# A change to a kernel

A Trainium2 kernel in Tile. Each change is traced through the code before it is run; then its result is given, and at the end why.

## The reference

~~~python
import numpy as np
def setup_inputs():
    B, S, D = 8, 2048, 2048
    return {
        "x": np.random.randn(B, S, D).astype(np.float32),
        "w": np.random.randn(D, D).astype(np.float32),
    }
def reference(x, w):
    cs = np.cumsum(x, axis=1)
    diff = cs - np.concatenate([np.zeros((cs.shape[0], 1, cs.shape[2]), dtype=np.float32), cs[:, :-1, :]], axis=1)
    return np.matmul(diff, w).astype(np.float32)
import numpy as _np_drawn
_drawn = setup_inputs
def setup_inputs():
    _np_drawn.random.seed(236103818)
    return _drawn()
~~~

## The kernel

This version passes the check below.

~~~python
from contextlib import ExitStack
import concourse.bass as bass
import concourse.tile as tile
from concourse import bass_isa, bass_utils, mybir
from concourse._compat import with_exitstack
from concourse.bass import ds, ts
from concourse.masks import make_identity
@with_exitstack
def kernel_body(
    ctx: ExitStack,
    tc: tile.TileContext,
    x: bass.AP,
    w: bass.AP,
    out: bass.AP,
):
    nc = tc.nc
    P = 128
    B, S, D = x.shape
    M = B * S
    K = D
    N = D
    KO = K // P
    KH = KO // 2
    NH = N // 2
    NB = 512
    f16 = mybir.dt.float16
    bf16 = mybir.dt.bfloat16
    f32 = mybir.dt.float32
    ADD = mybir.AluOpType.add
    SUB = mybir.AluOpType.subtract
    MUL = mybir.AluOpType.mult
    MAX = mybir.AluOpType.max
    AX = mybir.AxisListType
    COPY = mybir.ActivationFunctionType.Copy
    ABS = mybir.ActivationFunctionType.Abs
    TOP = 4096.0
    ROW = 16000.0
    TINY = 1e-30
    EARLY = 3
    PLAIN = EARLY + 1
    KQ = KO // 4
    x2 = x.rearrange("b s d -> (b s) d")
    out2 = out.rearrange("b s d -> (b s) d")
    const = ctx.enter_context(tc.tile_pool(name="const", bufs=1))
    W = [const.tile([P, 4 * NH], f32, name=f"W{k}") for k in range(KH)]
    whole = [t.rearrange("p (a h n) -> p a h n", a=2, h=2) for t in W]
    pieces = [
        t.bitcast(f16).rearrange("p (i n j c) -> p i j n c", i=4, j=2, c=NB) for t in W
    ]
    B11, T1, B12, T2, B21, T3, B22, T4 = (
        [p[:, i // 2, i % 2] for p in pieces] for i in range(8)
    )
    wmax = const.tile([P, 2 * KO], f32, name="wmax")
    wred = const.tile([P, 1], f32, name="wred")
    uw = const.tile([P, 1], f32, name="uw")
    uinv = const.tile([P, 1], f32, name="uinv")
    fin = ctx.enter_context(tc.tile_pool(name="fin", bufs=2))
    small = ctx.enter_context(tc.tile_pool(name="small", bufs=3))
    xhpool = ctx.enter_context(tc.tile_pool(name="xh", bufs=2))
    xtpool = ctx.enter_context(tc.tile_pool(name="xT", bufs=2))
    psum = ctx.enter_context(tc.tile_pool(name="ps", bufs=1, space=bass.MemoryType.PSUM))
    def bring(t0, count):
        xf = [fin.tile([P, K], f32, name="fin") for _ in range(count)]
        for r in range(count):
            nc.sync.dma_start(xf[r], x2[ds((t0 + r) * P, P), :])
        return xf
    def prepare(xf):
        m = small.tile([P, 2], f32, name="m")
        sx = small.tile([P, 2], f32, name="sx")
        xT = xtpool.tile([P, 2, KO, P], f16, name="xT")
        for r in range(len(xf)):
            mr, sr = m[:, r : r + 1], sx[:, r : r + 1]
            xh = xhpool.tile([P, K], f16, name="xh")
            nc.scalar.activation(xh, xf[r], ABS, accum_out=mr)
            nc.vector.tensor_scalar(mr, mr, TINY, 1.0 / ROW, MAX, MUL)
            nc.vector.reciprocal(sr, mr)
            nc.scalar.activation(xh, xf[r], COPY, scale=sr)
            nc.sync.dma_start_transpose(xT[:, r], xh)
        return m, xT
    def unscale(m, count):
        u = small.tile([P, 2], f32, name="u")
        nc.vector.tensor_scalar(u[:, :count], m[:, :count], uw, None, MUL)
        return u
    with tc.tile_pool(name="ring", bufs=7) as ring, tc.tile_pool(
        name="o", bufs=3
    ) as opool, tc.tile_pool(name="first", bufs=1) as first:
        eye = first.tile([P, P], f32, name="eye")
        make_identity(nc, eye)
        xP = first.tile([P, EARLY, KO, P], bf16, name="xP")
        def resting(q, r):
            return whole[KH - 1 - q][:, r // 2, 1, ds(r % 2 * NB, NB)]
        def load_x(q):
            for r in range(EARLY):
                nc.sync.dma_start(
                    resting(q, r), x2[ds(r * P, P), ds(q * KQ * P, KQ * P)]
                )
        def turn(t, xf, i):
            v = psum.tile([P, NB], f32, name=f"V{i % 2}")
            for kk in range(KQ):
                at = ds(kk * P, P)
                nc.tensor.transpose(v[:, at], xf[:, at], eye)
            t = t.rearrange("p k m -> p (k m)")
            if i % 2 == 0:
                nc.scalar.copy(t, v)
            else:
                nc.vector.tensor_copy(t, v)
        def turn_x(q):
            for r in range(EARLY):
                turn(xP[:, r, ds(q * KQ, KQ), :], resting(q, r), q * EARLY + r)
        wb = {}
        def fetch(h, ko):
            wt = whole[ko % KH][:, ko // KH, h, :]
            nc.sync.dma_start(wt, w[ds(ko * P, P), ds(h * NH, NH)])
        def taken(h, ko):
            wt = whole[ko % KH][:, ko // KH, h, :]
            i = h * KO + ko
            b = wb[h, ko] = ring.tile([P, NH], bf16, name="wb")
            nc.scalar.copy(b, wt)
            nc.vector.tensor_reduce(
                wmax[:, i : i + 1], wt, AX.X, MAX, apply_absolute_value=True
            )
        def plain(h, r, ko):
            for n in range(NH // NB):
                nc.tensor.matmul(
                    ps[r][:, ds(n * NB, NB)],
                    xP[:, r, ko, :],
                    wb[h, ko][:, ds(n * NB, NB)],
                    start=(ko == 0),
                    stop=(ko == KO - 1),
                )
        def put(c, rows, columns):
            nc.gpsimd.dma_start(out2[rows, columns], c)
        def plain_out(h, r):
            c = opool.tile([P, NH], f32, name="o")
            if r % 2 == 0:
                nc.scalar.copy(c, ps[r])
            else:
                nc.vector.tensor_copy(c, ps[r])
            done.append((c, ds(r * P, P), ds(h * NH, NH)))
        load_x(0)
        done = []
        for h in range(2):
            ps = [psum.tile([P, NH], f32, name=n) for n in ("X", "Y", "Z")]
            for ko in range(KO - KQ):
                if h == 0 and ko % KQ == 2:
                    load_x(ko // KQ + 1)
                fetch(h, ko)
                if h == 0 and ko % KQ == 0 and ko == 0:
                    turn_x(0)
                taken(h, ko)
                for r in range(EARLY):
                    plain(h, r, ko)
                if h == 0 and ko % KQ == 2:
                    turn_x(ko // KQ + 1)
            if h == 1:
                late = bring(EARLY, 1)
            for ko in range(KO - KQ, KO):
                fetch(h, ko)
            for ko in range(KO - KQ, KO):
                taken(h, ko)
            if h == 1:
                late_x = xtpool.tile([P, 2, KO, P], bf16, name="xT")[:, 0]
                for q in range(4):
                    turn(late_x[:, ds(q * KQ, KQ), :], late[0][:, ds(q * NB, NB)], q)
                nc.vector.tensor_reduce(wred, wmax, AX.X, MAX)
                last = nc.gpsimd.partition_all_reduce(uw, wred, P, bass_isa.ReduceOp.max)
                nc.vector.tensor_scalar(uw, uw, TINY, 1.0 / TOP, MAX, MUL)
                nc.vector.reciprocal(uinv, uw)
                with tc.issue_after(last.ins):
                    for c, rows, columns in done:
                        put(c, rows, columns)
                done = []
            for r in range(EARLY):
                for ko in range(KO - KQ, KO):
                    plain(h, r, ko)
                plain_out(h, r)
        for c, rows, columns in done:
            put(c, rows, columns)
        def block(dst, a, h, k, engine):
            src = whole[k][:, a, h, :].rearrange("p (n c) -> p n c", c=NB)
            if engine is nc.vector:
                nc.vector.tensor_scalar(dst[k], src, uinv, None, MUL)
            else:
                nc.scalar.activation(dst[k], src, COPY, scale=uinv)
        def less(dst, p, q):
            for k in range(KH):
                nc.vector.tensor_tensor(dst[k], p[k], q[k], SUB)
        for k in range(KH):
            block(B11, 0, 0, k, nc.vector if k % 4 == 3 else nc.scalar)
            block(B12, 0, 1, k, nc.vector)
        ready = prepare(bring(PLAIN, 2))
        for k in range(KH):
            block(B21, 1, 0, k, nc.vector)
            block(B22, 1, 1, k, nc.scalar)
        V = [psum.tile([P, NB], f32, name=f"V{n}") for n in range(2)]
        X = psum.tile([P, NH], f32, name="X")
        for a in range(2):
            for h in range(2):
                for k in range(KH):
                    for n in range(NH // NB):
                        nc.tensor.matmul(
                            X[:, ds(n * NB, NB)] if h else V[n],
                            late_x[:, a * KH + k, :],
                            ((B11, B12), (B21, B22))[a][h][k][:, n, :],
                            start=(a == 0 and k == 0),
                            stop=(a == 1 and k == KH - 1),
                        )
        rows = ds(EARLY * P, P)
        for n in range(2):
            c = opool.tile([P, NH], f32, name="o")
            nc.scalar.activation(c[:, :NB], V[n], COPY, scale=uw)
            put(c[:, :NB], rows, ds(n * NB, NB))
        c = opool.tile([P, NH], f32, name="o")
        nc.scalar.activation(c, X, COPY, scale=uw)
        put(c, rows, ds(NH, NH))
        less(T1, B12, B11)
        less(T2, B22, T1)
        less(T3, B22, B12)
        less(T4, B21, T2)
    class Part:
        def __init__(self, ap):
            self.all = ap
        def __getitem__(self, k):
            return self.all[:, k // 4, ds(k % 4 * P, P)]
    cpool = ctx.enter_context(tc.tile_pool(name="C", bufs=1))
    dpool = ctx.enter_context(tc.tile_pool(name="D", bufs=2))
    def product(ps, a, b, first):
        for k in range(KH):
            for n in range(NH // NB):
                nc.tensor.matmul(
                    ps[:, ds(n * NB, NB)],
                    a[k],
                    b[k][:, n, :],
                    start=(first and k == 0),
                    stop=(k == KH - 1),
                    skip_group_check=True,
                )
    for t0 in range(PLAIN, M // P, 2):
        m, xT = ready if t0 == PLAIN else prepare(bring(t0, 2))
        u = unscale(m, 2)
        x0, x1 = xT[:, 0], xT[:, 1]
        u0, u1 = u[:, 0:1], u[:, 1:2]
        A11, A12, A21, A22 = (
            Part(t[:, ds(h * KH, KH), :].rearrange("p (n k) m -> p n (k m)", n=2))
            for t in (x0, x1)
            for h in range(2)
        )
        at = KH // 2 * (t0 // 2 % 2)
        S1, S2, S3, S4 = (Part(B12[at + i]) for i in range(4))
        nc.vector.tensor_tensor(S1.all, A21.all, A22.all, ADD)
        nc.vector.tensor_tensor(S2.all, S1.all, A11.all, SUB)
        nc.vector.tensor_tensor(S3.all, A11.all, A21.all, SUB)
        nc.vector.tensor_tensor(S4.all, A12.all, S2.all, SUB)
        X = psum.tile([P, NH], f32, name="X")
        Y = psum.tile([P, NH], f32, name="Y")
        Z = psum.tile([P, NH], f32, name="Z")
        C11, C12, C22 = (
            cpool.tile([P, NH], f32, name=n) for n in ("C11", "C12", "C22")
        )
        C21 = dpool.tile([P, NH], f32, name="C21")
        def add(dst, ps, scale, other):
            nc.vector.scalar_tensor_tensor(dst, ps, scale, other, MUL, ADD)
        r0, r1 = ds(t0 * P, P), ds((t0 + 1) * P, P)
        product(X, A11, B11, True)
        nc.scalar.activation(C12, X, COPY, scale=u0)
        nc.scalar.activation(C21, X, COPY, scale=u1)
        product(Z, S1, T1, True)
        add(C22, Z, u1, C21)
        product(Y, S2, T2, True)
        add(C12, Y, u0, C12)
        product(Z, S4, B22, False)
        add(C12, Z, u0, C12)
        nc.sync.dma_start(out2[r0, NH:], C12)
        product(Y, S3, T3, False)
        add(C22, Y, u1, C22)
        nc.sync.dma_start(out2[r1, NH:], C22)
        product(X, A12, B21, False)
        nc.scalar.activation(C11, X, COPY, scale=u0)
        nc.sync.dma_start(out2[r0, :NH], C11)
        product(Y, A22, T4, False)
        add(C21, Y, u1, C21)
        nc.sync.dma_start(out2[r1, :NH], C21)
_INS = ['x', 'w']
_OUTS = [((8, 2048, 2048), 'float32')]
def kernel(**inputs):
    import numpy as _np
    import concourse.bacc as _bacc
    import concourse.tile as _tile
    from concourse import mybir as _mybir
    from concourse.bass_utils import run_bass_kernel_spmd as _run
    nc = _bacc.Bacc("TRN2", target_bir_lowering=False, num_devices=1)
    arrays, args = {}, []
    for name in _INS:
        a = _np.ascontiguousarray(inputs[name])
        if a.dtype.kind in "iu":
            a = a.astype(_np.int64)
        arrays[f"in_{name}_dram"] = a
        args.append(nc.dram_tensor(f"in_{name}_dram", a.shape, _mybir.dt.from_np(a.dtype), kind="ExternalInput").ap())
    for i, (shape, dtype) in enumerate(_OUTS):
        dt = _mybir.dt.from_np(_np.dtype(dtype))
        args.append(nc.dram_tensor(f"out_{i}_dram", shape, dt, kind="ExternalOutput").ap())
    with _tile.TileContext(nc) as tc:
        kernel_body(tc, *args)
    r = _run(nc, [arrays], core_ids=[0])
    got = tuple(r.results[0][f"out_{i}_dram"] for i in range(len(_OUTS)))
    return got[0]
~~~

## The check

Each version is built for the chip and then run in the instruction-level simulator with its race detector on. The run must end, and the outputs must be finite and agree with the reference within bounds. A version can fail by a data race, a semaphore race, a deadlock, NaN or inf, wrong values, a read of memory that it has not written, or a refusal by the build. The simulator fills memory that was never written with NaN and refuses most reads of bytes that still belong to an earlier tile. Tile gives a tile its slot at its first write; tiles of one tag take their slots in the order in which the code first writes them, while other ready work may be reordered; a deadlock over slots is found when the kernel is built.

## Change 1, to the kernel above

~~~diff
--- before.py
+++ after.py
@@ -33,8 +33,8 @@
     AX = mybir.AxisListType
     COPY = mybir.ActivationFunctionType.Copy
     ABS = mybir.ActivationFunctionType.Abs
-    TOP = 4096.0
-    ROW = 16000.0
+    TOP = 2048.0
+    ROW = 4000.0
     TINY = 1e-30
     EARLY = 3
     PLAIN = EARLY + 1
@@ -55,35 +55,39 @@
     uw = const.tile([P, 1], f32, name="uw")
     uinv = const.tile([P, 1], f32, name="uinv")
     fin = ctx.enter_context(tc.tile_pool(name="fin", bufs=2))
-    small = ctx.enter_context(tc.tile_pool(name="small", bufs=3))
-    xhpool = ctx.enter_context(tc.tile_pool(name="xh", bufs=2))
-    xtpool = ctx.enter_context(tc.tile_pool(name="xT", bufs=2))
+    small = ctx.enter_context(tc.tile_pool(name="small", bufs=6))
+    xtpools = [
+        ctx.enter_context(tc.tile_pool(name=f"xT{r}", bufs=2 + r)) for r in range(2)
+    ]
     psum = ctx.enter_context(tc.tile_pool(name="ps", bufs=1, space=bass.MemoryType.PSUM))
-    def bring(t0, count):
-        xf = [fin.tile([P, K], f32, name="fin") for _ in range(count)]
-        for r in range(count):
-            nc.sync.dma_start(xf[r], x2[ds((t0 + r) * P, P), :])
-        return xf
-    def prepare(xf):
-        m = small.tile([P, 2], f32, name="m")
-        sx = small.tile([P, 2], f32, name="sx")
-        xT = xtpool.tile([P, 2, KO, P], f16, name="xT")
-        for r in range(len(xf)):
-            mr, sr = m[:, r : r + 1], sx[:, r : r + 1]
-            xh = xhpool.tile([P, K], f16, name="xh")
-            nc.scalar.activation(xh, xf[r], ABS, accum_out=mr)
-            nc.vector.tensor_scalar(mr, mr, TINY, 1.0 / ROW, MAX, MUL)
-            nc.vector.reciprocal(sr, mr)
-            nc.scalar.activation(xh, xf[r], COPY, scale=sr)
-            nc.sync.dma_start_transpose(xT[:, r], xh)
+    def bring(t):
+        xf = fin.tile([P, K], f32, name="fin")
+        return xf, nc.sync.dma_start(xf, x2[ds(t * P, P), :])
+    def measure(t, xf):
+        m = small.tile([P, 1], f32, name="m")
+        xT = xtpools[t % 2].tile([P, KO, P], f16, name=f"xT{t % 2}")
+        return m, xT, nc.scalar.activation(
+            xT.rearrange("p k m -> p (k m)"), xf, ABS, accum_out=m
+        )
+    def invert(m):
+        s = small.tile([P, 1], f32, name="s")
+        nc.vector.tensor_scalar(m, m, TINY, 1.0 / ROW, MAX, MUL)
+        return s, nc.vector.reciprocal(s, m)
+    def narrow(xf, s):
+        xh = xf.bitcast(f16)[:, :K]
+        return xh, nc.scalar.activation(xh, xf, COPY, scale=s)
+    def prepare(t):
+        xf, _ = bring(t)
+        m, xT, _ = measure(t, xf)
+        s, _ = invert(m)
+        xh, _ = narrow(xf, s)
+        nc.sync.dma_start_transpose(xT, xh)
         return m, xT
-    def unscale(m, count):
-        u = small.tile([P, 2], f32, name="u")
-        nc.vector.tensor_scalar(u[:, :count], m[:, :count], uw, None, MUL)
-        return u
     with tc.tile_pool(name="ring", bufs=7) as ring, tc.tile_pool(
         name="o", bufs=3
-    ) as opool, tc.tile_pool(name="first", bufs=1) as first:
+    ) as opool, tc.tile_pool(name="first", bufs=1) as first, tc.tile_pool(
+        name="pv", bufs=1, space=bass.MemoryType.PSUM
+    ) as pvpool:
         eye = first.tile([P, P], f32, name="eye")
         make_identity(nc, eye)
         xP = first.tile([P, EARLY, KO, P], bf16, name="xP")
@@ -95,7 +99,7 @@
                     resting(q, r), x2[ds(r * P, P), ds(q * KQ * P, KQ * P)]
                 )
         def turn(t, xf, i):
-            v = psum.tile([P, NB], f32, name=f"V{i % 2}")
+            v = pvpool.tile([P, NB], f32, name=f"V{i % 2}")
             for kk in range(KQ):
                 at = ds(kk * P, P)
                 nc.tensor.transpose(v[:, at], xf[:, at], eye)
@@ -153,15 +157,15 @@
                 if h == 0 and ko % KQ == 2:
                     turn_x(ko // KQ + 1)
             if h == 1:
-                late = bring(EARLY, 1)
+                late, _ = bring(EARLY)
             for ko in range(KO - KQ, KO):
                 fetch(h, ko)
             for ko in range(KO - KQ, KO):
                 taken(h, ko)
             if h == 1:
-                late_x = xtpool.tile([P, 2, KO, P], bf16, name="xT")[:, 0]
+                late_x = xtpools[0].tile([P, KO, P], bf16, name="xT0")
                 for q in range(4):
-                    turn(late_x[:, ds(q * KQ, KQ), :], late[0][:, ds(q * NB, NB)], q)
+                    turn(late_x[:, ds(q * KQ, KQ), :], late[:, ds(q * NB, NB)], q)
                 nc.vector.tensor_reduce(wred, wmax, AX.X, MAX)
                 last = nc.gpsimd.partition_all_reduce(uw, wred, P, bass_isa.ReduceOp.max)
                 nc.vector.tensor_scalar(uw, uw, TINY, 1.0 / TOP, MAX, MUL)
@@ -188,11 +192,11 @@
         for k in range(KH):
             block(B11, 0, 0, k, nc.vector if k % 4 == 3 else nc.scalar)
             block(B12, 0, 1, k, nc.vector)
-        ready = prepare(bring(PLAIN, 2))
+        got = {PLAIN: prepare(PLAIN), PLAIN + 1: prepare(PLAIN + 1)}
         for k in range(KH):
             block(B21, 1, 0, k, nc.vector)
             block(B22, 1, 1, k, nc.scalar)
-        V = [psum.tile([P, NB], f32, name=f"V{n}") for n in range(2)]
+        V = [pvpool.tile([P, NB], f32, name=f"V{n}") for n in range(2)]
         X = psum.tile([P, NH], f32, name="X")
         for a in range(2):
             for h in range(2):
@@ -222,8 +226,38 @@
             self.all = ap
         def __getitem__(self, k):
             return self.all[:, k // 4, ds(k % 4 * P, P)]
-    cpool = ctx.enter_context(tc.tile_pool(name="C", bufs=1))
-    dpool = ctx.enter_context(tc.tile_pool(name="D", bufs=2))
+    class Quarter:
+        def __init__(self, ap):
+            self.all = ap
+        def __getitem__(self, k):
+            return self.all[:, ds(k * P, P)]
+    inpool = ctx.enter_context(tc.tile_pool(name="inner", bufs=1))
+    def blocks_of(b, name):
+        i = inpool.tile([P, 3, 4, NB], f16, name=name)
+        Q1, Q2, Q4 = ([i[:, j, k, :] for k in range(4)] for j in range(3))
+        t11, t12, t21, t22 = (
+            [t[:, n, :] for t in b[4 * a : 4 * a + 4]] for a in range(2) for n in range(2)
+        )
+        for dst, p, q in ((Q1, t12, t11), (Q2, t22, Q1), (t12, t22, t12), (Q4, t21, Q2)):
+            for k in range(4):
+                nc.vector.tensor_tensor(dst[k], p[k], q[k], SUB)
+        return t11, t21, t22, Q1, Q2, t12, Q4
+    in2 = blocks_of(B21, "in2")
+    in4 = blocks_of(T4, "in4")
+    class Part:
+        def __init__(self, ap):
+            self.all = ap
+        def __getitem__(self, k):
+            return self.all[:, k // 4, ds(k % 4 * P, P)]
+        def half(self, n):
+            return Quarter(self.all[:, n, :])
+    class Quarter:
+        def __init__(self, ap):
+            self.all = ap
+        def __getitem__(self, k):
+            return self.all[:, ds(k * P, P)]
+    cpool = ctx.enter_context(tc.tile_pool(name="C", bufs=4))
+    psum4 = ctx.enter_context(tc.tile_pool(name="ps4", bufs=1, space=bass.MemoryType.PSUM))
     def product(ps, a, b, first):
         for k in range(KH):
             for n in range(NH // NB):
@@ -235,51 +269,173 @@
                     stop=(k == KH - 1),
                     skip_group_check=True,
                 )
-    for t0 in range(PLAIN, M // P, 2):
-        m, xT = ready if t0 == PLAIN else prepare(bring(t0, 2))
-        u = unscale(m, 2)
-        x0, x1 = xT[:, 0], xT[:, 1]
-        u0, u1 = u[:, 0:1], u[:, 1:2]
-        A11, A12, A21, A22 = (
-            Part(t[:, ds(h * KH, KH), :].rearrange("p (n k) m -> p n (k m)", n=2))
-            for t in (x0, x1)
+    def product_in(ps, a, b, first):
+        for k in range(4):
+            nc.tensor.matmul(
+                ps, a[k], b[k], start=(first and k == 0), stop=(k == 3), skip_group_check=True
+            )
+    last = {}
+    def after(engine, ask):
+        if engine in last:
+            with tc.issue_after(last[engine].ins):
+                said = ask()
+        else:
+            said = ask()
+        last[engine] = said[-1] if isinstance(said, tuple) else said
+        return said
+    def both(ps):
+        return ps.unsqueeze(1).to_broadcast([P, 2, NB])
+    def halves(c):
+        return c.rearrange("p (n c) -> p n c", c=NB)
+    def keep(dst, ps, scale):
+        after("act", lambda: nc.scalar.activation(dst, ps, COPY, scale=scale))
+    def add(dst, ps, scale):
+        after(
+            "dve", lambda: nc.vector.scalar_tensor_tensor(dst, ps, scale, dst, MUL, ADD)
+        )
+    def put(c, t, h):
+        after(
+            "sp", lambda: nc.sync.dma_start(out2[ds(t * P, P), ds(h * NH, NH)], c)
+        )
+    def total(dst, p, q, op):
+        after("dve", lambda: nc.vector.tensor_tensor(dst.all, p.all, q.all, op))
+    def new_c():
+        return cpool.tile([P, NH], f32, name="c")
+    def double(name):
+        return (psum4 if name == "V" else psum).tile([P, NH], f32, name=name)
+    END = M // P
+    units = {}
+    came = {}
+    def fetch_x(t):
+        if t < END:
+            came[t], _ = after("sp", lambda: bring(t))
+    def ready(t):
+        if t >= END:
+            return
+        xf = came.pop(t)
+        m, xT, _ = after("act", lambda: measure(t, xf))
+        s, _ = after("dve", lambda: invert(m))
+        xh, _ = after("act", lambda: narrow(xf, s))
+        after("sp", lambda: nc.sync.dma_start_transpose(xT, xh))
+        got[t] = m, xT
+    def unit(t):
+        u = small.tile([P, 1], f32, name="u")
+        after("dve", lambda: nc.vector.tensor_scalar(u, got[t][0], uw, None, MUL))
+        return u
+    def parts(t):
+        xT = got[t][1]
+        return [
+            Part(xT[:, ds(h * KH, KH), :].rearrange("p (n k) m -> p n (k m)", n=2))
             for h in range(2)
-        )
-        at = KH // 2 * (t0 // 2 % 2)
-        S1, S2, S3, S4 = (Part(B12[at + i]) for i in range(4))
-        nc.vector.tensor_tensor(S1.all, A21.all, A22.all, ADD)
-        nc.vector.tensor_tensor(S2.all, S1.all, A11.all, SUB)
-        nc.vector.tensor_tensor(S3.all, A11.all, A21.all, SUB)
-        nc.vector.tensor_tensor(S4.all, A12.all, S2.all, SUB)
-        X = psum.tile([P, NH], f32, name="X")
-        Y = psum.tile([P, NH], f32, name="Y")
-        Z = psum.tile([P, NH], f32, name="Z")
-        C11, C12, C22 = (
-            cpool.tile([P, NH], f32, name=n) for n in ("C11", "C12", "C22")
-        )
-        C21 = dpool.tile([P, NH], f32, name="C21")
-        def add(dst, ps, scale, other):
-            nc.vector.scalar_tensor_tensor(dst, ps, scale, other, MUL, ADD)
-        r0, r1 = ds(t0 * P, P), ds((t0 + 1) * P, P)
-        product(X, A11, B11, True)
-        nc.scalar.activation(C12, X, COPY, scale=u0)
-        nc.scalar.activation(C21, X, COPY, scale=u1)
-        product(Z, S1, T1, True)
-        add(C22, Z, u1, C21)
-        product(Y, S2, T2, True)
-        add(C12, Y, u0, C12)
-        product(Z, S4, B22, False)
-        add(C12, Z, u0, C12)
-        nc.sync.dma_start(out2[r0, NH:], C12)
-        product(Y, S3, T3, False)
-        add(C22, Y, u1, C22)
-        nc.sync.dma_start(out2[r1, NH:], C22)
-        product(X, A12, B21, False)
-        nc.scalar.activation(C11, X, COPY, scale=u0)
-        nc.sync.dma_start(out2[r0, :NH], C11)
-        product(Y, A22, T4, False)
-        add(C21, Y, u1, C21)
-        nc.sync.dma_start(out2[r1, :NH], C21)
+        ]
+    def sums(t0):
+        A11, A12 = parts(t0)
+        A21, A22 = parts(t0 + 1)
+        S1, S2, S4 = (Part(B12[3 * (t0 // 2 % 2) + j]) for j in range(3))
+        total(S1, A21, A22, ADD)
+        total(A21, A11, A21, SUB)
+        total(S2, S1, A11, SUB)
+        total(S4, A12, S2, SUB)
+        return S1, S2, A21, S4
+    def sums_in(a, b):
+        a11, a12, a21, a22 = a.half(0), a.half(1), b.half(0), b.half(1)
+        s1, s2, s3, s4 = (Quarter(B12[6 + j // 2][:, j % 2, :]) for j in range(4))
+        total(s1, a21, a22, ADD)
+        total(s3, a11, a21, SUB)
+        total(s2, s1, a11, SUB)
+        total(s4, a12, s2, SUB)
+        return a11, a12, a22, s1, s2, s3, s4
+    def group(t0, X, Y, Z, V):
+        g, h = t0, t0 + 2
+        q, e = V[:, :NB], V[:, NB:]
+        A11g, A12g = parts(g)
+        A11h, A12h = parts(h)
+        ug, uh = unit(g), unit(h)
+        a11, a12, a22, s1, s2, s3, s4 = sums_in(A12g, A12h)
+        t11, t21, t22, Q1, Q2, Q3, Q4 = in2
+        product(X, A11g, B11, True)
+        Cg = new_c()
+        keep(Cg, X, ug)
+        product(Y, A11h, B11, True)
+        Ch = new_c()
+        keep(Ch, Y, uh)
+        Sg = sums(g)
+        y, z = Z[:, :NB], Z[:, NB:]
+        product_in(q, a11, t11, True)
+        add(Cg[:, :NB], q, ug)
+        product_in(y, a12, t21, True)
+        add(Cg[:, :NB], y, ug)
+        product_in(e, s1, Q1, True)
+        product_in(q, s2, Q2, False)
+        add(Cg[:, NB:], q, ug)
+        ready(h + 1)
+        product_in(z, s4, t22, True)
+        add(Cg[:, NB:], z, ug)
+        add(Cg[:, NB:], e, ug)
+        put(Cg, g, 0)
+        product_in(y, a22, Q4, True)
+        add(Ch[:, :NB], y, uh)
+        add(Ch[:, NB:], e, uh)
+        product_in(q, s3, Q3, False)
+        add(halves(Ch), both(q), uh)
+        put(Ch, h, 0)
+        ready(g + 4)
+        def rest(t, X, S):
+            S1, S2, S3, S4 = S
+            u0, u1 = (ug, vg) if t == g else (uh, vh)
+            product(X, S2, T2, False)
+            C12 = new_c()
+            keep(C12, X, u0)
+            product(Z, S1, T1, True)
+            C22 = new_c()
+            keep(C22, Z, u1)
+            if t == g:
+                ready(h + 4)
+            else:
+                ready(g + 5)
+            product(X, S3, T3, False)
+            add(C22, X, u1)
+            put(C22, t + 1, 1)
+            product(Z, S4, B22, False)
+            add(C12, Z, u0)
+            put(C12, t, 1)
+        vg = unit(g + 1)
+        Sh = sums(h)
+        vh = unit(h + 1)
+        fetch_x(h + 4)
+        fetch_x(g + 5)
+        rest(g, X, Sg)
+        A22g, A22h = parts(g + 1)[1], parts(h + 1)[1]
+        a11, a12, a22, s1, s2, s3, s4 = sums_in(A22g, A22h)
+        fetch_x(h + 5)
+        rest(h, Y, Sh)
+        fetch_x(g + 8)
+        t11, t21, t22, Q1, Q2, Q3, Q4 = in4
+        Cg, Ch = new_c(), new_c()
+        product_in(q, a11, t11, True)
+        keep(Cg[:, :NB], q, vg)
+        product_in(X[:, :NB], a12, t21, False)
+        product_in(e, s1, Q1, True)
+        product_in(q, s2, Q2, False)
+        keep(Cg[:, NB:], q, vg)
+        product_in(X[:, NB:], s4, t22, False)
+        add(Cg[:, NB:], e, vg)
+        add(Cg, X, vg)
+        put(Cg, g + 1, 0)
+        product_in(Y[:, :NB], a22, Q4, False)
+        product_in(q, s3, Q3, False)
+        keep(halves(Ch), both(q), vh)
+        add(Ch[:, NB:], e, vh)
+        add(Ch, Y, vh)
+        put(Ch, h + 1, 0)
+    order = "XYZ"
+    fetch_x(PLAIN + 2)
+    fetch_x(PLAIN + 3)
+    ready(PLAIN + 2)
+    fetch_x(PLAIN + 4)
+    for t0 in range(PLAIN, END, 4):
+        group(t0, *(double(n) for n in order), double("V"))
+        order = order[2] + order[:2]
 _INS = ['x', 'w']
 _OUTS = [((8, 2048, 2048), 'float32')]
 def kernel(**inputs):
~~~

### Trace

1. The hunks, in order.
- `TOP` 4096 to 2048 and `ROW` 16000 to 4000: scale constants.
- Pools: `small` bufs 3 to 6; `xh` removed; `xT` split into `xT0` (2 slots) and `xT1` (3 slots), each tile [P,16,128] f16, 4 KiB. `bring`, `measure`, `invert`, `narrow`, `prepare` handle one row tile; the f16 rows now lie inside `xf`.
- `V0`/`V1` move to PSUM pool `pv`, closed with the first phase.
- `late`, `late_x`, `got` replace the two-row forms.
- `blocks_of` builds `in2`, `in4` (12 KiB each) and overwrites parts of `B21` and `T4`. `C` becomes one tag with 4 slots; `ps4` holds `V` (2 banks).
- The main loop becomes `group`, four row tiles per trip, chained by `after`.

2. Does SBUF fit? First phase: W 131072, fin 16384, xT 8192+12288, ring 14336, o 12288, eye 512, xP 12288 = 207360 bytes. Small tiles at 32 bytes: 18×32=576, const 128+96=224. Total 208160. Main phase: 131072+16384+20480+24576 (`inner`)+16384 (`C`)+800 = 209696. The old first phase was 131072+16384+8192+16384+39424+288+224 = 211968, and that build is known to fit. The new peak is lower, so space closes.

3. PSUM: `X`,`Y`,`Z` take 6 banks and `V0`,`V1` take 2. After the `with`, `ps4` takes those 2. Eight banks in each phase, and each matmul output is 512 fp32, one bank.

4. Is `xh = xf.bitcast(f16)[:, :K]` safe as output of an activation reading `xf`? Output element i lies at byte 2i, input i at 4i. An ascending stream writes only bytes of elements at or below i/2, already read. The Trainium skill's ScalarE page gives one element per cycle per lane; the two-port split that spoils overlapped copies belongs to VectorE. The transpose reads those same 4096 bytes and `xf` stays live until it ends. Source dtype is 2-byte, partitions are 128.

5. `measure` uses `xT` as f16 scratch with `accum_out=m`, and the transpose overwrites all of it after `narrow`, which needs `s`, which needs `m`. The dependency is real, and the overwrite is full: 16×128=2048 elements.

6. Range: |x|·4000/sum is at most 4000. Scaled w is at most 2048. `T4` combines four blocks, at most 8192; inner `Q4 = t21-(t22-(t12-t11))` combines four quarters of it, at most 32768, below f16's 65504. With 4096 it could have reached 65536, which explains the halving. Activation sums over two levels are at most 9×4000=36000. No infinity.

7. `blocks_of(B21)`: `b[4a:4a+4]` and `[:, n, :]` give t11,t12,t21,t22. Q1=t12−t11 reads t12 before `(t12, t22, t12)` overwrites it; Q2=t22−Q1; Q4=t21−Q2. Are raw `B21` or `T4` read later? `less(T4, B21, T2)` and the late row products precede; `group` calls `product` only with B11, T1, T2, T3, B22. Closed. The return order matches `t11, t21, t22, Q1, Q2, Q3, Q4`.

8. Scratch in B12: g=4 gives indices 0..2, h=6 gives 3..5, inner sums use 6 and 7. No overlap. `sums`: S1=A21+A22, then A21=A11−A21 (S3), S2=S1−A11, S4=A12−S2. A21 is read for S1 before its overwrite, and A22 stays intact for the second `sums_in`.

9. First inner product, trip g=4, h=6. X=P1g goes to Cg, Y=P1h to Ch. q=p1 to Cg left; y=p2 to Cg left. e=p5; q=p1+p6 to Cg right; z=p3 and e to Cg right. That is p1+p2 and p1+p6+p3+p5, correct. Then y=p4 to Ch left, e to Ch right, q+=p7 to both halves: p1+p6+p7+p4 and p1+p6+p7+p5, correct.

10. Do the `start` flags clear a live sum? y and z are separate banks of Z, q and e of V. The Trainium skill's PSUM page says `first_mm` clears its own bank only. Between p1 and p6 in q nothing starts in q. X and Y get no start until the next group.

11. `rest(g, X, Sg)`: X=P1+P6 to C12 with ug; Z=P5 to C22 with vg; X+=P7 to C22; Z+=P3 to C12. Correct for rows g, g+1, right columns. X now holds P1+P6+P7. The tail adds p2 to X left and p3 to X right, keeps p1 and p1+p6 from q, adds e on the right, then X: P4 of the outer scheme is complete. For h, Y left gets p4, q with p7 is kept to both halves, e goes right, then Y. Scales vg, vh and rows g+1, h+1 match.

12. xT slots. xT0 order: late,4,6,8,10,12. Tile 8 needs tile 4's slot: its reads (A11g, `sums(g)`, a11, a12) all precede `ready(g+4)`. Tile 10 needs tile 6's; `Sh = sums(h)` precedes `rest(g)`. xT1: 5,7,9,11,13; tile 9 has the third slot while S3 and A22 of 5 and 7 live. Tile 11 needs 5's slot in the next group. No cycle.

13. fin slots: fetch 6,7, ready 6, fetch 8, ready 7,8, fetch 10,9, ready 10, fetch 11, ready 9, fetch 12. At most two live, and each third fetch follows the transpose releasing its slot on the same sp chain. Middle trip g=64: ready 67,68, fetch 70,69, ready 70, fetch 71, ready 69, fetch 72; the same. Last trip: g=124, h=126, ready 127, fetched as h+5 by group 120; later numbers reach END=128 and return. Every `came.pop` has its entry.

14. small: m order 4,5,6,7,8,10,9,11; 9 reuses 4's slot after `unit(4)`, 11 reuses 6's after `unit(6)`. u uses four per group out of six; vg of the next trip reuses ug after `rest(g)`. c: the fifth tile needs Cg, whose `put` is earlier. Could the chains oppose these waits? Each edge points to an earlier instruction of the same engine, and each slot counted in steps 12 to 14 is freed by accesses that stand earlier in the code than the write that needs it, so every wait goes backwards in the code.

15. Operand legality. `both(q)` is a PSUM source with step 0 in a free dimension, [P,2,512], matching `halves(c)`; VectorE has one PSUM tensor input, the other being `dst` in SBUF. ScalarE reads PSUM legally. `after` takes `said[-1]` of tuples, each ending in an instruction. `last`, `put` and `Quarter` are rebound after their earlier uses. Whether the broadcast call accepts this slice is unprinted, but its shape [P,1,512] to [P,2,512] is consistent.

16. No fault found. Two-level f16 sums add some rounding, near the bf16 error of the first rows; the bounds are not printed. The riskiest new access is the in-place `narrow`, closed by the 2i versus 4i byte order. The forecast is a pass, with remaining doubt on builder acceptance of the overlap and broadcast.

Verdict before the run: it passes the check (chance of passing: 83 in 100).

### Result

The version passed the check.

## Why change 1 passed

A near version deadlocked:

~~~text
DeadlockException: Deadlock detected!
Tile fin_773 (needed by I-774, InstDMACopy from kernel.py::65) is waiting for a slot of tag 'fin' (without tag= or offset=, a tile's tag is its name) of pool 'fin' (bufs=2); all of that tag's slots are held by fin_769, fin_771.
If the tiles on a line above must be live at the same time, raise bufs= for their tag or give some of them another tag.
  line 457, in kernel: with _tile.TileContext(nc) as tc:
~~~

From that version to this one:

~~~diff
--- before.py
+++ after.py
@@ -56,5 +56,5 @@
     uinv = const.tile([P, 1], f32, name="uinv")
     fin = ctx.enter_context(tc.tile_pool(name="fin", bufs=2))
-    small = ctx.enter_context(tc.tile_pool(name="small", bufs=3))
+    small = ctx.enter_context(tc.tile_pool(name="small", bufs=6))
     xtpools = [
         ctx.enter_context(tc.tile_pool(name=f"xT{r}", bufs=2 + r)) for r in range(2)
@@ -430,7 +430,8 @@
         put(Ch, h + 1, 0)
     order = "XYZ"
-    for t in (PLAIN + 2, PLAIN + 3, PLAIN + 4):
-        fetch_x(t)
+    fetch_x(PLAIN + 2)
+    fetch_x(PLAIN + 3)
     ready(PLAIN + 2)
+    fetch_x(PLAIN + 4)
     for t0 in range(PLAIN, END, 4):
         group(t0, *(double(n) for n in order), double("V"))
~~~

The easiest place to break is the `fin` ring: two slots, with loads and transposes tied in one order on the sp queue by `after`. Each `fetch_x` writes a new `fin` tile. A tile is released only after its last reader, the `dma_start_transpose(xT, xh)` inside `ready`, because `xh` is a view of `xf`.

The near version fetched tiles 6, 7 and 8 before `ready(PLAIN + 2)`. Tiles 6 and 7 fill both slots. The load of tile 8 needs tile 6's slot, whose transpose is issued after that load through `tc.issue_after`: a cycle. The message shows it: `fin_773` waits, with `fin_769` and `fin_771` holding both slots. Matching these names to tiles 8, 6 and 7 is likely, since the message gives no tile indices.

Here `ready(PLAIN + 2)` stands before `fetch_x(PLAIN + 4)`, so the release comes first. Inside `group` the same balance holds: ready 7, 8, fetch 10, 9, ready 10, fetch 11, ready 9, fetch 12.

`small` also needed its rise from 3. With three slots, `vh` would need `ug`'s slot while later `rest(g)` work on the dve chain still reads `ug`. That deadlock alone was not run. The deciding rule, two slots against one queue's order, comes from the code and the message.

The trace in hindsight. Step 13 decides it: its fetch and ready order, recounted, is right for the first, middle and last trips, and keeps at most two `fin` tiles live.

Step 6 miscounts in "Activation sums over two levels are at most 9×4000=36000": the bound holds, but no activation sum spans two levels. `sums_in` receives raw `A12` or `A22` parts, never outer sums, so no activation sum has more than four terms: 16000. The range conclusion stands.

The space totals, PSUM banks and scratch indices recount correctly. Steps 4 and 15 leaned on unprinted behaviour, the in-place activation and the broadcast call; the pass settles both for the build and the simulator, not for the chip. It also settles step 16's doubt about rounding for this input.

To carry over. When a change chains loads and transposes in one queue's order, count the live input tiles before each fetch: the transpose that frees the needed slot must stand earlier in that chain, in the prologue as well as in the loop.
